# A change to a kernel

A Trainium2 kernel in Tile. Each change is traced through the code before it is run; then its result is given, and at the end why.

## The inputs

From the reference program:

~~~python
D_MODEL = 1024
BATCH = 1
SEQ = 256
DEPTH = 2
GRID_W = 64
Q_BLOCK = 128
HEAD_DIM = 64
ROPE_THETA = 10000.0
RMS_EPS = 1e-6
LN_EPS = 1e-5
A_HEADS = 4
A_KV_HEADS = 2
B_HEADS = 4
NA_WIN_H = 8
NA_WIN_W = 16
C_HEADS = 4
C_NOPE = 64
C_ROPE = 32
C_V = 64
C_Q_RANK = 192
C_KV_RANK = 128
D_CH = 256
CONV_W = 31
N_BRANCH = 4
MIX_W = 256
D_FF = 2816
N_EXPERTS = 8
TOP_K = 2
D_FF_EXPERT = 3584
ALPHA = (2 * DEPTH) ** 0.25
BETA = (8 * DEPTH) ** -0.25
D_IN = ((A_HEADS + 2 * A_KV_HEADS) * HEAD_DIM + 3 * B_HEADS * HEAD_DIM
        + C_Q_RANK + C_KV_RANK + C_ROPE + 2 * D_CH + N_BRANCH * D_MODEL)
kernel_name = 'hybrid_gated_encoder_block'
~~~

The reference program's inputs, by name, type and shape:

~~~text
x: float32 [1, 256, 1024]
ln_in_g: float32 [1024]
ln_in_b: float32 [1024]
w_in: float32 [2, 1024, 6240]
a_q_norm: float32 [2, 64]
a_k_norm: float32 [2, 64]
b_rpb: float32 [2, 4, 15, 31]
c_q_norm: float32 [2, 192]
c_kv_norm: float32 [2, 128]
c_w_uq: float32 [2, 192, 384]
c_w_ukv: float32 [2, 128, 512]
d_conv_w: float32 [2, 31, 1, 256]
d_conv_b: float32 [2, 256]
d_ln_g: float32 [2, 256]
d_ln_b: float32 [2, 256]
w_branch: float32 [2, 4, 256, 1024]
w_out: float32 [2, 1024, 1024]
ln_mix_g: float32 [2, 1024]
ln_mix_b: float32 [2, 1024]
ffn_w1: float32 [1, 1024, 2816]
ffn_w3: float32 [1, 1024, 2816]
ffn_w2: float32 [1, 2816, 1024]
moe_router: float32 [1, 1024, 8]
moe_w1: float32 [1, 8, 1024, 3584]
moe_w3: float32 [1, 8, 1024, 3584]
moe_w2: float32 [1, 8, 3584, 1024]
ln_ffn_g: float32 [2, 1024]
ln_ffn_b: float32 [2, 1024]
~~~

## The kernel

This version passes the check below. Parts that the changes do not touch are left out, as marked.

~~~python
import math
from contextlib import ExitStack, nullcontext
import numpy as np
import concourse.bass as bass
import concourse.tile as tile
from concourse import mybir
from concourse.bass import ds
from concourse.masks import make_identity
F32 = mybir.dt.float32
F32R = mybir.dt.float32r
BF16 = mybir.dt.bfloat16
I32 = mybir.dt.int32
# ... lines 13 to 15 left out
AX = mybir.AxisListType
PSUM = bass.MemoryType.PSUM
D = 1024
S = 256
DEPTH = 2
GRID_W = 64
FF = 2816
NE = 8
FFE = 3584
NU = 42
ALPHA = (2 * DEPTH) ** 0.25
LN_EPS = 1e-5
RMS_EPS = 1e-6
CONV = 31
# ... lines 30 to 38 stand in the diff
    seq = []
    for l in range(DEPTH):
        for c, n in (("A", 2048), ("Bqk", 2048)):
            seq += [((c, l, u), n) for u in range(2)]
        seq.append((("Bv", l, 0), 2048))
        seq += [(("C", l, u), 1408) for u in range(2)]
        seq += [(("glu", l, u), 2048) for u in range(2)]
        for n in range(4):
            seq += [(("gate", l, n, h, u), 2048) for h in range(2) for u in range(2)]
            seq.append((("branch", l, n), 2048))
        seq += [(("out", l, h, u), 2048) for h in range(2) for u in range(2)]
        if l == 0:
            seq += [(("f1", j, u), 2048) for j in range(FF // 256) for u in range(2)]
            seq += [(("f2", j), 2048) for j in range(FF // 256)]
    place, off = {}, 0
    for k, n in seq:
        place[k] = (off, n)
        off += 128 * n
    return place, off
PLACE, PRE = _units()
def trunk(tc, A, out):
    nc = tc.nc
    ctx = ExitStack()
    pool = lambda name, **kw: ctx.enter_context(tc.tile_pool(name=name, **kw))
    cst = pool("cst", bufs=1)
    rawp = pool("raw", bufs=4)
# ... lines 65 to 70 stand in the diff
    sps = pool("sps", bufs=2, space=PSUM)
    trp = pool("trp", bufs=2, space=PSUM)
    def f(ap):
        return ap.bitcast(F32)
    def load_gb(i):
        g = lnp.tile([128, 2 * D], F32, name="gb")
        src = A["lnp"]
        nc.sync.dma_start(g, bass.AP(tensor=src.tensor, offset=src.offset + i * 2 * D, ap=[[0, 128], [1, 2 * D]]))
        return g.rearrange("p (a d) -> p a d", a=2)
    x_in = xp.tile([128, 2, D], F32, name="x")
    for t in range(2):
        nc.sync.dma_start(x_in[:, t], A["x"][t * 128:(t + 1) * 128, :])
    gb0 = load_gb(0)
# ... lines 84 to 91 stand in the diff
        raw = (pool or rawp).tile([128, 2048], F32, name="raw", tag=tag, **({"bufs": bufs} if bufs else {}))
        for i in range(parts):
            c = slice(i * n // parts, (i + 1) * n // parts)
            nc.sync.dma_start(raw[:, c], src[:, c])
        return raw
    def split(raw, n=2048):
        w = Split(n)
        for h in range(2):
            w.half(raw, h)
        return w
    class Split:
# ... lines 103 to 109 stand in the diff
            (eng or nc.vector).tensor_tensor(wl, raw[:, h * self.n:(h + 1) * self.n], f(wh), op=ALU.subtract)
        def half(self, raw, h, eng=None):
            self.high(raw, h)
            self.low(raw, h, eng)
        def at(self, a, n):
            h, a = divmod(a, self.n)
            return [w[:, a:a + n] for w in self.w[h]]
    later, ahead = [], []
    def unit(*key):
        for _ in range(5):
            if later:
                later.pop(0)()
        if ahead:
            ahead.pop(0)()
        off, n = PLACE[key]
        src = A["wpre"]
        return split(fetch(bass.AP(tensor=src.tensor, offset=src.offset + off, ap=[[n, 128], [1, n]]), n=n), n)
    def hilo(hi, lo, src, eng=None):
        nc.scalar.activation(hi, src, AF.Copy)
        (eng or nc.vector).tensor_tensor(lo, src, f(hi), op=ALU.subtract)
    def mm3(ps, ops, start, stop):
        n = len(ops)
        for q, (i, j) in enumerate(((0, 2), (0, 3), (1, 2))):
            for k, o in enumerate(ops):
                nc.tensor.matmul(ps, o[i], o[j], start=start and q == 0 and k == 0, stop=stop and q == 2 and k == n - 1)
    def rsqrt(out, var, scale, eps):
        n = out.shape[-1]
        if scale is None:
            nc.vector.tensor_scalar(out, var, eps, None, op0=ALU.add)
        else:
            nc.vector.tensor_scalar(out, var, scale, eps, op0=ALU.mult, op1=ALU.add)
# ... lines 141 to 152 left out
    def scaled(xn, gb, mean, rs):
        for h in range(2):
            c = slice(h * 512, (h + 1) * 512)
            nc.vector.scalar_tensor_tensor(xn[:, c], xn[:, c], mean, gb[:, 0, c],
                                           op0=ALU.subtract, op1=ALU.mult)
            nc.vector.scalar_tensor_tensor(xn[:, c], xn[:, c], rs, gb[:, 1, c],
                                           op0=ALU.mult, op1=ALU.add)
    class NormOfSums:
        def __init__(self, xn, gb):
            self.xn, self.gb = xn, gb
            self.half = [slice(h * 512, (h + 1) * 512) for h in range(2)]
# ... lines 164 to 185 left out
    class Residual:
        def __init__(self, x, ps, gb):
            self.x, self.ps, self.gb, self.xn, self.st = x, ps, gb, None, {}
        def half(self, t, h):
            c = slice(h * 512, (h + 1) * 512)
            xn = self.xn[:, t, c]
            nc.vector.scalar_tensor_tensor(xn, self.x[t][:, c], ALPHA, self.ps[t][h], op0=ALU.mult, op1=ALU.add)
            nc.vector.bn_stats(self.st[t][:, h], xn)
# ... lines 194 to 204 left out
    def spin(ps, n):
        for _ in range(n):
            nc.tensor.matmul(ps, ident, ident, start=True, stop=True)
    def transposed(t, src, idle=0):
        for j in range(2):
            ps = trp.tile([128, 4, 128], F32, name="tr")
# ... lines 211 to 216 left out
    def gemm_tok(keys, n, by_tile=False):
        ps = [mm.tile([128, 512], F32, name="mm") for _ in range(2)]
        per = 8 // len(keys)
        todo = []
        for u, key in enumerate(keys):
            w = unit(*key)
            todo += [(t, u, w) for t in range(2)]
            if not by_tile:
                part(todo, ps, per, n, False)
                todo = []
        part(sorted(todo, key=lambda a: a[0]), ps, per, n)
        return ps
    def part(todo, ps, per, n, by_tile=True):
        for h in (None,) if by_tile else (0, 1):
            for t, u, w in todo:
                for g in (h,) if h is not None else (0, 1):
                    ops = []
# ... lines 234 to 237 left out
    def gemm_feat(keys):
        ps = [mm.tile([128, 2, 128], F32, name="mm") for _ in range(4)]
        for u, key in enumerate(keys):
            w = unit(*key)
            for h in range(2):
                for b in range(4):
                    ops = []
# ... lines 245 to 258 left out
    def blocks(i, *shapes):
        z, off, out = zp.tile([128, 2048], F32, name="z", tag=f"z{i}"), 0, []
        for p, a, n in shapes:
            out.append(z[:p, off:off + a * n].rearrange("p (a n) -> p a n", a=a))
            off += a * n
        return out
# ... lines 265 to 289 left out
                ptp = trp.tile([128, 2, S], F32, name="tr")
# ... lines 291 to 294 left out
            yp = trp.tile([128, S], F32, name="tr")
# ... lines 296 to 299 left out
    def mixer(l, xs, gb):
        x = []
        with tc.tile_pool(name=f"mix{l}", bufs=1, reuse_waits="tile") as mp:
            with tc.manual_schedule() if l == 0 else nullcontext():
                pa = [mm.tile([128, 512], F32, name="mm") for _ in range(2)]
# ... lines 305 to 344 left out
                ps = trp.tile([128, 3, 128], F32, name="tr")
# ... lines 346 to 359 left out
            pc = gemm_tok([("C", l, 0), ("C", l, 1)], 352)
# ... lines 361 to 371 left out
                ps = trp.tile([128, 3, 128], F32, name="tr")
# ... lines 373 to 383 left out
                pq = mm.tile([128, 512], F32, name="mm")
                pk = mm.tile([128, 512], F32, name="mm")
# ... lines 386 to 409 left out
                    ps = trp.tile([128, 4, 128], F32, name="tr")
# ... lines 411 to 437 left out
            for n in range(4):
# ... lines 439 to 444 left out
                        ps = trp.tile([128, S], F32, name="tr")
# ... lines 446 to 455 left out
                        ps = trp.tile([128, S], F32, name="tr")
# ... lines 457 to 462 left out
                gate = []
                for h in range(2):
                    pg = gemm_tok([("gate", l, n, h, 0), ("gate", l, n, h, 1)], 512)
                    g = mp.tile([128, 2, 512], F32, name="gate", bufs=3)
# ... lines 467 to 478 left out
                for t in range(2):
                    for h in range(2):
                        ps = mm.tile([128, 512], F32, name="mm")
                        ops = []
# ... lines 483 to 485 left out
                        mm3(ps, ops, True, True)
                        c = slice(h * 512, (h + 1) * 512)
                        if n == 0:
                            nc.vector.tensor_tensor(merged[:, t, c], ps, gate[h][:, t], op=ALU.mult)
                        else:
                            nc.vector.tensor_tensor(gate[h][:, t], ps, gate[h][:, t], op=ALU.mult)
                            nc.vector.tensor_tensor(merged[:, t, c], merged[:, t, c], gate[h][:, t], op=ALU.add)
# ... lines 493 to 496 left out
    def swiglu(fp, ps):
        s = fp.tile([128, 256], F32, name="fs", bufs=2)
        nc.scalar.activation(s, ps[:, 0:256], AF.Silu)
        nc.vector.tensor_tensor(s, ps[:, 256:512], s, op=ALU.mult)
        return s
    def ffn(xs, gb):
        with tc.tile_pool(name="ffn", bufs=1, reuse_waits="tile") as fp:
            x = []
            for t in range(2):
                x.append(xs(t))
                transposed(t, x[t], 2)
            gt = gb()
            nj = FF // 256
            hh, hl = [], []
            z, = blocks(0, (128, 4, 512))
            for j in range(nj):
                ps = gemm_tok([("f1", j, 0), ("f1", j, 1)], 512)
                tr = trp.tile([128, 2, S], F32, name="tr")
                for t in range(2):
                    s = swiglu(fp, ps[t])
                    for i in range(2):
                        nc.tensor.transpose(tr[:, i, t * 128:(t + 1) * 128], s[:, i * 128:(i + 1) * 128], ident)
                if j < 2:
                    a, b = (z[:, i].bitcast(F32R).rearrange("p (t s) -> p t s", t=2) for i in (2 * j, 2 * j + 1))
                else:
                    a = fp.tile([128, 2, S], F32R, name="hh", bufs=nj - 2)
                    b = fp.tile([128, 2, S], F32R, name="hl", bufs=nj - 2)
                hilo(a, b, tr)
                hh.append(a)
                hl.append(b)
            po = [[mm.tile([128, 512], F32, name="mm") for _ in range(2)] for _ in range(2)]
            def second(j, t, w, k):
                tt = slice(t * 128, (t + 1) * 128)
                for h in range(2):
                    mm3(po[t][h], [(hh[j][:, k, tt], hl[j][:, k, tt], *w.at(k * D + h * 512, 512))],
                        j == 0 and k == 0, j == nj - 1 and k == 1)
            for j in range(nj - 2):
                w = unit("f2", j)
                for k, t in ((0, 0), (0, 1), (1, 0), (1, 1)):
                    second(j, t, w, k)
            ws = [(j, unit("f2", j)) for j in (nj - 2, nj - 1)]
            for t in range(2):
                for j, w in ws:
# ... lines 540 to 596 stand in the diff
            top = ep.tile(sh, F32, name="top")
            idx = ep.tile([128, 2, 8], U32, name="idx")
# ... lines 599 to 605 stand in the diff
                    ps = trp.tile([128, 4, 128], F32, name="tr")
                    for i in range(4):
                        k = 4 * j + i
                        nc.tensor.transpose(ps[:, i], x[t][:, k * 128:(k + 1) * 128], ident)
                    copies[j](xT[:, t, 4 * j:4 * j + 4], ps)
                for j in range(2):
# ... lines 612 to 618 stand in the diff
                lg = ep.tile([128, NE], F32, name="lg", bufs=2)
                nc.scalar.activation(lg, lp, AF.Copy)
                return lg
            def two(t, lg):
                nc.vector.max(top[:, t], lg)
                nc.vector.max_index(idx[:, t], top[:, t], lg)
                nc.vector.tensor_tensor(oh2[:, t], iota[:, None, 0:NE].to_broadcast([128, 2, NE]),
                                        idx[:, t, 0:2, None].to_broadcast([128, 2, NE]), op=ALU.is_equal)
                nc.vector.tensor_tensor(selb[:, t], oh2[:, t, 0], oh2[:, t, 1], op=ALU.add)
                if t:
                    nc.tensor.matmul(pp[:, 1], tri[:, 1], selb[:, 0], start=True, stop=False)
                nc.tensor.matmul(pp[:, t], tri[:, 0], selb[:, t], start=t == 0, stop=True)
# ... lines 631 to 843 stand in the diff
                for t in range(2):
                    for h in range(2):
                        c = norms[t].finish(h)
                        nc.sync.dma_start(out[t * 128:(t + 1) * 128, c], acc[t][:, c])
    def first(t):
        if t == 0:
            st_in[:] = [stats(x_in[:, i]) for i in range(2)]
        scaled(x_in[:, t], gb0, *st_in[t])
        return x_in[:, t]
    st_in = []
    xs = first
# ... lines 855 to 859 left out
    ctx.close()
def _halves(n):
    return np.concatenate([np.arange(0, n, 2), np.arange(1, n, 2)])
def _constants():
    def table(rot):
        t = np.arange(S)
# ... lines 866 to 869 left out
        ang = np.concatenate([row[:, None] * inv, col[:, None] * inv], axis=-1).astype(np.float32)
        return np.cos(ang).astype(np.float32), np.sin(ang).astype(np.float32)
    kc = np.zeros((128, K_N), np.float32)
    for rot, c0, s0 in ((64, K_CA, K_SA), (32, K_CC, K_SC)):
        cos, sin = table(rot)
        for t in range(2):
            r = slice(t * 128, (t + 1) * 128)
            kc[:, c0 + t * rot:c0 + (t + 1) * rot] = np.concatenate([cos[r], cos[r]], axis=1)
            kc[:, s0 + t * rot:s0 + (t + 1) * rot] = np.concatenate([-sin[r], sin[r]], axis=1)
    kc[:, K_IO:K_IO + 128] = np.arange(128, dtype=np.float32)[None, :]
    return kc
def _layout(inp):
# ... lines 882 to 889 left out
    for key, (off, n) in PLACE.items():
        kind = key[0]
        if kind in ("A", "Bqk", "C", "glu"):
            _, l, u = key
            rows = w_in[l, u * 512:(u + 1) * 512]
            if kind == "A":
                blk = rows[:, colA]
            elif kind == "C":
# ... lines 898 to 900 left out
        elif kind == "Bv":
            blk = w_in[key[1]][:, 1024:1280]
        elif kind == "gate":
            _, l, b, h, u = key
            c = 2144 + b * D + h * 512
            blk = w_in[l, u * 512:(u + 1) * 512, c:c + 512]
        elif kind == "branch":
            blk = w_br[key[1], key[2]]
            if key[2] == 0:
                blk = blk[np.concatenate([h * 64 + np.arange(64) for h in (0, 2, 1, 3)])]
        elif kind == "out":
            _, l, h, u = key
            blk = w_out[l, u * 512:(u + 1) * 512, h * 512:(h + 1) * 512]
        elif kind == "f1":
            _, j, u = key
            r, c = slice(u * 512, (u + 1) * 512), slice(j * 256, (j + 1) * 256)
            blk = np.concatenate([f1[r, c], f3[r, c]], axis=1)
        else:
            blk = f2[key[1] * 256:(key[1] + 1) * 256]
# ... lines 920 to 931 stand in the diff
    cvw, cvb = np.asarray(inp["d_conv_w"]), np.asarray(inp["d_conv_b"])
    dg, db = np.asarray(inp["d_ln_g"]), np.asarray(inp["d_ln_b"])
    for l in range(DEPTH):
        for h in range(4):
            sm[l, :, h * 64:(h + 1) * 64] = aq[l]
        for h in range(2):
            sm[l, :, 256 + h * 64:256 + (h + 1) * 64] = ak[l]
        sm[l, :, SM_CQ] = cq[l, :128]
        sm[l, :64, SM_CQ + 1] = cq[l, 128:]
        sm[l, :, SM_CKV] = ckv[l]
        for c in range(2):
            r = slice(c * 128, (c + 1) * 128)
# ... lines 944 to 955 left out
    rows = S // GRID_W
    tok = np.arange(S)
# ... lines 958 to 962 left out
    bias = np.full((DEPTH, 4, S, S), -1.0e30, np.float32)
    qi, ki = np.nonzero(ok)
    bias[:, :, qi, ki] = rpb[:, :, dr[qi, ki], dc[qi, ki]]
    biasB = bias.reshape(DEPTH, 4, 2, 128, S).transpose(0, 1, 3, 2, 4)
    lnp = np.stack([np.stack([np.asarray(inp[n + "_g"])[l] if l is not None else np.asarray(inp[n + "_g"]),
                              np.asarray(inp[n + "_b"])[l] if l is not None else np.asarray(inp[n + "_b"])])
                    for n, l in (("ln_in", None), ("ln_mix", 0), ("ln_ffn", 0), ("ln_mix", 1), ("ln_ffn", 1))]).reshape(-1, 2 * D)
    router = np.asarray(inp["moe_router"])[0].reshape(8, 128, NE).transpose(1, 0, 2)
    arrays = {"x": np.asarray(inp["x"])[0], "wpre": wpre, "wmoe": wmoe, "sm": sm, "cw": cw, "biasB": biasB,
              "lnp": lnp, "router": router, "kc": _constants()}
    return {k: np.ascontiguousarray(v) for k, v in arrays.items()}
def kernel(**inputs):
# ... lines 975 to 980 left out
    out = nc.dram_tensor("y", (S, D), F32, kind="ExternalOutput").ap()
# ... lines 982 to 984 left out
    return r.results[0]["y"].reshape(1, S, D)
~~~

## The check

Each version is built for the chip and then run in the instruction-level simulator with its race detector on. The run must end, and the outputs must be finite and agree with the reference within bounds. A version can fail by a data race, a semaphore race, a deadlock, NaN or inf, wrong values, a read of memory that it has not written, or a refusal by the build. The simulator fills memory that was never written with NaN and refuses most reads of bytes that still belong to an earlier tile. Tile gives a tile its slot at its first write; tiles of one tag take their slots in the order in which the code first writes them, while other ready work may be reordered; a deadlock over slots is found when the kernel is built.

## Change 1, to the kernel above

~~~diff
--- before.py
+++ after.py
@@ -30,9 +30,8 @@
 PAD = CONV // 2
 CAP = 128
 NZ = 7
-LAG = 2
 NW = 5
-NR2 = 2
+NR2 = 1
 SM_G, SM_CQ, SM_CKV, SM_CW, SM_CB, SM_LG, SM_LB, SM_N = 0, 384, 386, 387, 449, 451, 453, 455
 K_CA, K_SA, K_CC, K_SC, K_IO, K_N = 0, 128, 256, 320, 384, 512
 def _units():
@@ -65,6 +64,7 @@
     wp = pool("w", bufs=NW)
     xp = pool("x", bufs=2)
     lnp = pool("ln", bufs=1)
+    xhp = pool("xhl", bufs=1)
     zp = pool("z", bufs=1)
     small = pool("small", bufs=2)
     mm = pool("mm", bufs=4, space=PSUM)
@@ -84,8 +84,8 @@
     iota = cst.tile([128, 128], F32, name="iota")
     ident = cst.tile([128, 128], F32, name="ident")
     make_identity(nc, ident)
-    xh = cst.tile([128, 2, 8, 128], F32R, name="xh")
-    xl = cst.tile([128, 2, 8, 128], F32R, name="xl")
+    xh = xhp.tile([128, 2, 8, 128], F32R, name="xh")
+    xl = xhp.tile([128, 2, 8, 128], F32R, name="xl")
     nhalf = cst.tile([128, 16], F32, name="nhalf")
     nc.vector.memset(nhalf, -0.5)
     def fetch(src, pool=None, tag="raw", bufs=None, n=2048, parts=1):
@@ -103,7 +103,8 @@
         def __init__(self, n=2048):
             self.n, self.w = n // 2, []
         def high(self, raw, h):
-            self.w.append([wp.tile([128, 1024], F32R, name=k)[:, :self.n] for k in ("wh", "wl")])
+            w = wp.tile([128, 2, 1024], F32R, name="w")
+            self.w.append([w[:, i, :self.n] for i in range(2)])
             nc.scalar.activation(self.w[h][0], raw[:, h * self.n:(h + 1) * self.n], AF.Copy)
         def low(self, raw, h, eng=None):
             wh, wl = self.w[h]
@@ -540,57 +541,80 @@
                     for k in range(2):
                         second(j, t, w, k)
             return Residual(x, po, gt)
-    order = []
-    for j in range(FFE // 256 + LAG):
-        order += [2 * j, 2 * j + 1] * (j < FFE // 256) + [28 + j - LAG] * (j >= LAG)
     moe_raw = []
+    PE = mybir.EngineType.PE
     def moe_fetch(n):
-        return fetch(A["wmoe"][0, order[n]], zp, f"z{n}")
+        return fetch(A["wmoe"][0, n], zp, f"z{n}")
+    def second_tasks(b):
+        nk = FFE // 128
+        seq = []
+        if b == 1:
+            for k in range(nk):
+                seq += [(k, h, 0, (k + 2 * h) % 4) for h in range(2)]
+        elif b == 2:
+            for k in range(nk):
+                seq += [(k, h, r, (r + 2 * (h + k)) % 4) for h in range(2) for r in range(2)]
+        elif b == 3:
+            for k in range(0, nk, 2):
+                seq += [(k, 0, 0, 0), (k, 0, 1, 1), (k, 0, 2, 2), (k, 1, 2, 3),
+                        (k + 1, 0, 0, 0), (k, 1, 0, 1), (k, 1, 1, 2), (k + 1, 0, 1, 3),
+                        (k + 1, 1, 1, 0), (k + 1, 1, 0, 1), (k + 1, 0, 2, 2), (k + 1, 1, 2, 3)]
+        else:
+            for k in range(nk):
+                seq += [(k, h, r, r) for h in range(2) for r in range(4)]
+        at = {}
+        for i, (k, h, r, q) in enumerate(seq):
+            at.setdefault((h, q), []).append(i)
+        first = {v[0] for v in at.values()}
+        last = {v[-1] for v in at.values()}
+        return [(*t, i in first, i in last) for i, t in enumerate(seq)]
+    TASKS = {b: second_tasks(b) for b in range(1, 5)}
+    BINS = {b: [[next(r for _, h_, r, q_, _, _ in TASKS[b] if (h_, q_) == (h, q)) for q in range(4)] for h in range(2)]
+            for b in TASKS}
     def moe(xs, gb):
         with tc.tile_pool(name="moe", bufs=1, reuse_waits="tile") as ep:
-            nj = FFE // 256
             src = A["wmoe"]
             ready = {}
             count = [0]
-            places = [(zp, f"z{n}", None) for n in range(NZ)] + [(rawp, "raw", None)] * 4 + [(ep, "raw2", NR2)] * NR2
-            first_places = list(places)
+            places = [(zp, f"z{n}", None) for n in range(NZ)] + [(rawp, "raw", None)] * 4
+            places += [(xhp, "xh", None), (xhp, "xl", None)]
+            places += [(wp, "w", None)] * NW + [(ep, "raw2", NR2)] * NR2
+            early = NZ + 4
+            first_places = [p for p in places]
             places[1:1] = [(lnp, "gb", None), (xp, "x", None)]
             ring = len(places)
-            def prefetch(i, p, tag, n):
-                ready[0, order[i]] = fetch(src[0, order[i]], p, tag, n)
+            order = []
+            for e in range(NE):
+                order += [(e, n) for n in range(8)] + [(e - 1, n) for n in (40, 41) if e]
+                order += [(e, n) for n in range(8, 40)]
+                order += [(e, n) for n in (40, 41) if e == NE - 1]
+            nxt = [0]
+            def fetch_next():
+                n = nxt[0]
+                nxt[0] += 1
+                e, i = order[n]
+                if n < NZ:
+                    ready[e, i] = moe_raw[n]
+                elif n < len(first_places):
+                    ready[e, i] = fetch(src[e, i], *first_places[n])
+                else:
+                    if places[count[0] % ring][1] == "gb" and n > len(order) - 40:
+                        count[0] += 1
+                    ready[e, i] = fetch(src[e, i], *places[count[0] % ring], parts=2 if n >= len(order) - 2 else 1)
+                    count[0] += 1
             def block(e, i):
-                if (e, i) in ready:
-                    return ready.pop((e, i))
-                late = e * NU + order.index(i) - NE * NU
-                if places[count[0] % ring][1] == "gb" and late > -36:
-                    count[0] += 1
-                raw = fetch(src[e, i], *places[count[0] % ring], parts=2 if late >= -2 else 1)
-                count[0] += 1
-                return raw
-            for n in range(NZ, ring - 2):
-                prefetch(n, *first_places[n])
-            prefetch(len(first_places), ep, "ey", None)
-            for n in range(NZ):
-                ready[0, order[n]] = moe_raw[n]
-            first_parts = []
-            steps = [(e, i) for e in range(NE) for i in order]
-            raws, parts = {}, {}
-            def high(n, h):
-                if h == 0:
-                    raws[n], parts[n] = block(*steps[n]), Split()
-                parts[n].high(raws[n], h)
-            def low(n, h, eng=None):
-                parts[n].low(raws[n], h, eng)
-            def half(q, eng=None):
-                high(q // 2, q % 2)
-                low(q // 2, q % 2, eng)
+                while (e, i) not in ready:
+                    fetch_next()
+                return ready.pop((e, i))
+            for n in range(early):
+                fetch_next()
             rt = ep.tile([128, 8, NE], F32, name="rt")
             nc.sync.dma_start(rt, A["router"])
             tri = ep.tile([128, 2, 128], BF16, name="tri")
             nc.vector.memset(tri, 1.0)
             nc.gpsimd.affine_select(tri[:, 0], tri[:, 0], pattern=[[1, 128]], compare_op=ALU.is_gt, fill=0.0,
                                     base=0, channel_multiplier=-1)
-            xT = ep.tile([128, 2, 8, 128], F32, name="rxT", tag="xe")
+            xT = ep.tile([128, 2, 8, 128], F32, name="rxT", tag="ey")
             sh = [128, 2, NE]
             pos = ep.tile(sh, F32, name="pos")
             selb = ep.tile(sh, BF16, name="selb")
@@ -599,7 +623,6 @@
             oh2 = ep.tile([128, 2, 2, NE], F32, name="oh2")
             pp = sps.tile([128, 2, NE], F32, name="s")
             x, lps = [], []
-            flat = lambda a, t: a[:, t].rearrange("p k c -> p (k c)")
             def logits(t, copies):
                 lps.append(sps.tile([NE, 128], F32, name="s"))
                 for j in range(2):
@@ -612,7 +635,7 @@
                     for k in range(4 * j, 4 * j + 4):
                         nc.tensor.matmul(lps[t], rt[:, k], xT[:, t, k], start=k == 0, stop=k == 7)
             def by_token(t):
-                lgT = ep.tile([NE, 128], F32, name="lgT", tag="fs", bufs=2)
+                lgT = ep.tile([NE, 128], F32, name="lgT", tag="fs", bufs=4)
                 nc.scalar.activation(lgT, lps[t], AF.Copy)
                 lp = trp.tile([128, NE], F32, name="tr")
                 nc.tensor.transpose(lp, lgT, ident[0:NE, 0:NE])
@@ -631,213 +654,260 @@
             def place(t):
                 nc.vector.scalar_tensor_tensor(pos[:, t], pp[:, t], 1.0, selb[:, t], op0=ALU.add, op1=ALU.mult)
             def places_of(e, off, oh=None, ts=(0, 1)):
-                oh = ep.tile([128, 2, 256], F32R, name="ohe") if oh is None else oh
+                oh = ep.tile([128, 2, 128], F32, name="oh", bufs=2) if oh is None else oh
                 for t in ts:
-                    for i in range(2):
-                        nc.vector.tensor_scalar(oh[:, t, i * 128:(i + 1) * 128], iota, off + 1.0,
-                                                pos[:, t, e + i:e + i + 1], op0=ALU.add, op1=ALU.is_equal)
+                    nc.vector.tensor_scalar(oh[:, t], iota, off + 1.0, pos[:, t, e:e + 1], op0=ALU.add, op1=ALU.is_equal)
                 return oh
-            pw = mm.tile([128, 512], F32, name="mm")
+            def gather(oh):
+                xe = ep.tile([128, 8, 128], F32, name="xe", bufs=2)
+                for j in range(2):
+                    ps = trp.tile([128, 4, 128], F32, name="tr")
+                    for i in range(4):
+                        k = 4 * j + i
+                        for t in range(2):
+                            nc.tensor.matmul(ps[:, i], x[t][:, k * 128:(k + 1) * 128], oh[:, t], start=t == 0, stop=t == 1)
+                    if j:
+                        nc.scalar.activation(xe[:, 4:8], ps, AF.Copy)
+                    else:
+                        nc.vector.tensor_copy(xe[:, 0:4], ps)
+                return xe
             scopy = lambda dst, src: nc.scalar.activation(dst, src, AF.Copy)
+            most = ep.tile([128, 1], F32, name="most")
+            mosti = ep.tile([128, 1], I32, name="mosti")
+            arm = ep.tile([128, NE], F32, name="arm")
+            armi = ep.tile([128, NE], I32, name="armi")
+            cnt = ep.tile([128, NE], F32, name="cnt")
             region = ExitStack()
             region.enter_context(tc.manual_schedule())
-            half(0)
             for t in range(2):
                 xs.begin(t)
-            high(0, 1)
-            high(1, 0)
             x.append(xs(0))
             x.append(xs(1))
-            scopy(flat(xh, 0), x[0])
             logits(0, (scopy, scopy))
             lg0 = by_token(0)
             logits(1, (scopy, nc.vector.tensor_copy))
-            nc.vector.tensor_tensor(flat(xl, 0), x[0], f(flat(xh, 0)), op=ALU.subtract)
             two(0, lg0)
-            spin(pw[:, 0:128], 2)
             place(0)
             oh = places_of(0, 0, ts=(0,))
-            scopy(flat(xh, 1), x[1])
             lg1 = by_token(1)
-            low(0, 1)
-            spin(pw[:, 0:128], 2)
             two(1, lg1)
-            spin(pw[:, 0:128], 2)
             place(1)
             places_of(0, 0, oh, (1,))
-            nc.vector.tensor_tensor(flat(xl, 1), x[1], f(flat(xh, 1)), op=ALU.subtract)
-            low(1, 0)
-            for q in range(3, NW):
-                half(q)
+            pc = sps.tile([128, NE], F32, name="s")
             for t in range(2):
-                nc.scalar.mul(x[t], x[t], ALPHA)
+                nc.tensor.matmul(pc, tri[:, 1], selb[:, t], start=t == 0, stop=t == 1)
+            nc.vector.tensor_copy(cnt, pc)
+            nc.vector.tensor_scalar(arm, cnt, 32.5, None, op0=ALU.is_gt)
+            for c in (64.5, 96.5):
+                nc.vector.scalar_tensor_tensor(arm, cnt, c, arm, op0=ALU.is_gt, op1=ALU.add)
+            nc.vector.tensor_copy(armi, arm)
+            nc.vector.tensor_reduce(most, cnt, axis=AX.X, op=ALU.max)
+            nc.vector.tensor_copy(mosti, most)
+            xe = gather(oh)
             gate = ep.tile(sh, F32, name="egate")
             w2 = ep.tile([128, 2], F32, name="rw2")
             w1 = ep.tile([128, 2], F32, name="rw1")
-            acc = x
             sums = ep.tile([128, 2, 2], F32, name="sums")
-            def weights(*_):
-                nc.vector.tensor_scalar(w1, w2, 1.0, None, op0=ALU.add)
-                nc.vector.reciprocal(w1, w1)
-                nc.vector.tensor_tensor(w2, w2, w1, op=ALU.mult)
-                for t in range(2):
-                    nc.vector.tensor_scalar(gate[:, t], oh2[:, t, 0], w1[:, t:t + 1], None, op0=ALU.mult)
-                    nc.vector.scalar_tensor_tensor(gate[:, t], oh2[:, t, 1], w2[:, t:t + 1], gate[:, t],
-                                                   op0=ALU.mult, op1=ALU.add)
-            def gather(xe, oh, ks):
-                for k in ks:
-                    ps = mm.tile([128, 2, 256], F32, name="mm")
-                    for b, a in enumerate((xh, xl)):
-                        for t in range(2):
-                            nc.tensor.matmul(ps[:, b], a[:, t, k], oh[:, t], start=t == 0, stop=t == 1)
-                    if k % 2:
-                        nc.scalar.activation(xe[:, k], ps, AF.Copy)
-                    else:
-                        nc.vector.tensor_copy(xe[:, k], ps)
-            new_xe = lambda: ep.tile([128, 8, 2, 256], F32R, name="xe")
+            acc = [ep.tile([128, D], F32, name="acc", bufs=2) for _ in range(2)]
+            nc.vector.tensor_tensor(w2, top[:, :, 1], top[:, :, 0], op=ALU.subtract)
+            nc.scalar.activation(w2, w2, AF.Exp)
+            nc.vector.tensor_scalar(w1, w2, 1.0, None, op0=ALU.add)
+            nc.vector.reciprocal(w1, w1)
+            nc.vector.tensor_tensor(w2, w2, w1, op=ALU.mult)
+            for t in range(2):
+                nc.vector.tensor_scalar(gate[:, t], oh2[:, t, 0], w1[:, t:t + 1], None, op0=ALU.mult)
+                nc.vector.scalar_tensor_tensor(gate[:, t], oh2[:, t, 1], w2[:, t:t + 1], gate[:, t],
+                                               op0=ALU.mult, op1=ALU.add)
+            for t in range(2):
+                nc.scalar.mul(acc[t], x[t], ALPHA)
+            region.close()
+            _, sel = nc.values_load_multi_w_load_instructions(armi[0:1, 0:NE], engines=[PE], min_val=0, max_val=3)
+            over = nc.values_load(mosti[0:1, 0:1], min_val=0, max_val=S)
             class Expert:
                 def __init__(self, e, oh, xe, inner=False):
                     self.e, self.oh, self.xe, self.inner = e, oh, xe, inner
-                    self.s0 = (e % 2) * 128
-                    self.ps, self.s, self.h, self.py = {}, {}, {}, None
-                def first(self, j, u, w):
-                    if u == 0:
-                        self.ps[j] = mm.tile([128, 512], F32, name="mm")
-                    c = slice(self.s0, self.s0 + 128)
-                    for h in range(2):
-                        ops = []
-                        for i in range(2 * h, 2 * h + 2):
-                            k = 4 * u + i
-                            ops.append((self.xe[:, k, 0, c], self.xe[:, k, 1, c], *w.at(i * 512, 512)))
-                        mm3(self.ps[j], ops, u == 0 and h == 0, u == 1 and h == 1)
-                def act(self, j):
-                    self.s[j] = swiglu(ep, self.ps.pop(j))
-                def turn(self, j):
-                    s = self.s.pop(j)
-                    tr = trp.tile([128, 2, 128], F32, name="tr")
-                    for i in range(2):
-                        nc.tensor.transpose(tr[:, i], s[:, i * 128:(i + 1) * 128], ident)
-                    h = ep.tile([128, 2, 2, 128], F32R, name="eh", bufs=3)
-                    hilo(h[:, 0], h[:, 1], tr)
-                    self.h[j] = h
-                def turn_places(self):
-                    tr = trp.tile([128, 2, 128], F32, name="tr")
-                    for t in range(2):
-                        nc.tensor.transpose(tr[:, t], f(self.oh[:, t, self.s0:self.s0 + 128]), ident)
-                    self.ohT = (zp if self.inner else ep).tile([128, 2, 128], F32R, name="ohT",
-                                                               tag=f"z{NZ - 1}" if self.inner else "ohT")
-                    nc.scalar.activation(self.ohT, tr, AF.Copy)
-                def second(self, j, w):
-                    if j == 0:
-                        self.py = [sps.tile([128, 512], F32, name="s") for _ in range(2)]
-                    h = self.h.pop(j)
-                    for k in range(2):
-                        for half in range(2):
-                            mm3(self.py[half], [(h[:, 0, k], h[:, 1, k], *w.at(k * D + half * 512, 512))],
-                                j == 0 and k == 0, j == nj - 1 and k == 1)
+                    self.ps, self.s, self.tr, self.h, self.w, self.py = {}, {}, {}, {}, {}, None
+                def blocks(self, *ns):
+                    for n in ns:
+                        if self.inner:
+                            self.w[n] = fetch(src[self.e, n], zp, f"z{n % NZ}")
+                        else:
+                            self.w[n] = block(self.e, n)
+                def arms(self, *fns):
+                    if self.inner:
+                        for fn in fns:
+                            fn(4)
+                    else:
+                        for a in tc.Switch({PE: sel[self.e]}, 4):
+                            for fn in fns:
+                                fn(a + 1)
+                def quad_places(self, q):
+                    self.ps[q] = [mm.tile([128, 512], F32, name="mm") for _ in range(4 if q < 3 else 2)]
+                def quad(self, q, lo=0, hi=8):
+                    def products(b):
+                        for k in range(lo, hi):
+                            if q < 3:
+                                w = self.w[8 * q + k]
+                                todo = [(self.ps[q][r][32 * c:32 * c + 32], r, w[:, c * 512:(c + 1) * 512])
+                                        for r in range(b) for c in range(4)]
+                            else:
+                                w = self.w[24 + k // 2]
+                                o = k % 2 * 1024
+                                todo = []
+                                for r in range(b):
+                                    for c in range(2):
+                                        g = 2 * (r % 2) + c
+                                        todo.append((self.ps[q][r // 2][32 * g:32 * g + 32], r,
+                                                     w[:, o + c * 512:o + (c + 1) * 512]))
+                            for ps, r, wc in todo:
+                                nc.tensor.matmul(ps, self.xe[:, k, 32 * r:32 * r + 32], wc, start=k == 0, stop=k == 7)
+                    return products
+                def act(self, q):
+                    self.s[q] = []
+                    for ps in self.ps.pop(q):
+                        s = ep.tile([128, 256], F32, name="fs", bufs=4)
+                        nc.scalar.activation(s, ps[:, 0:256], AF.Silu)
+                        nc.vector.tensor_tensor(s, ps[:, 256:512], s, op=ALU.mult)
+                        self.s[q].append(s)
+                def turn_places(self, q):
+                    self.tr[q] = [trp.tile([128, 2, 2, 128], F32, name="tr") for _ in range(2 if q < 3 else 1)]
+                def turn(self, q):
+                    def products(b):
+                        for r in range(b if q < 3 else (b + 1) // 2):
+                            for i in range(2):
+                                nc.tensor.transpose(self.tr[q][r // 2][:, r % 2, i], self.s[q][r][:, i * 128:(i + 1) * 128],
+                                                    ident)
+                    return products
+                def turned(self, q):
+                    self.s.pop(q)
+                    self.h[q] = []
+                    for i, tr in enumerate(self.tr.pop(q)):
+                        h = ep.tile([128, 2, 2, 128], F32, name="eh", bufs=4)
+                        if i:
+                            nc.vector.tensor_copy(h, tr)
+                        else:
+                            nc.scalar.activation(h, tr, AF.Copy)
+                        self.h[q].append(h)
+                def second_places(self):
+                    self.py = [sps.tile([128, 512], F32, name="s") for _ in range(2)]
+                def second(self, q):
+                    def products(b):
+                        n = 8 if q < 3 else 4
+                        for k, half, r, g, first, last in TASKS[b]:
+                            if not 8 * q <= k < 8 * q + n:
+                                continue
+                            c, f_ = k // 2 % 4, k % 2
+                            if q < 3:
+                                i, cc = r, 32 * c
+                            else:
+                                i, cc = r // 2, 32 * (2 * (r % 2) + c)
+                            w = self.w[28 + k // 2]
+                            o = f_ * D + half * 512
+                            nc.tensor.matmul(self.py[half][32 * g:32 * g + 32],
+                                             self.h[q][i // 2][:, i % 2, f_, cc:cc + 32], w[:, o:o + 512],
+                                             start=first, stop=last)
+                    return products
+                def where_places(self):
+                    self.wtr = trp.tile([128, 2, 2, 128], F32, name="tr")
+                def where(self, b):
+                    for half in range(2):
+                        for t in range(2):
+                            for g in range(4):
+                                r = BINS[b][half][g]
+                                nc.tensor.matmul(self.wtr[32 * g:32 * g + 32, half, t], self.oh[:, t, 32 * r:32 * r + 32],
+                                                 ident, start=True, stop=True)
+                def wheres(self):
+                    self.ohT = ep.tile([128, 2, 2, 128], F32R, name="ohT")
+                    nc.scalar.activation(self.ohT, self.wtr, AF.Copy)
                 def evacuate(self):
-                    inner = self.inner
-                    self.y = ep.tile([128, 2, D], F32R, name="ey", tag="raw2" if inner else "ey", **({"bufs": NR2} if inner else {}))
+                    self.y = ep.tile([128, 2, D], F32R, name="ey", tag="ey")
                     for h in range(2):
                         c = slice(h * 512, (h + 1) * 512)
                         hilo(self.y[:, 0, c], self.y[:, 1, c], self.py[h])
                 def add(self, *parts):
                     for t, h in parts or ((0, 0), (0, 1), (1, 0), (1, 1)):
                         c = slice(h * 512, (h + 1) * 512)
-                        ps = mm.tile([128, 512], F32, name="mm")
-                        nc.tensor.matmul(ps, self.ohT[:, t], self.y[:, 0, c], start=True, stop=False)
-                        nc.tensor.matmul(ps, self.ohT[:, t], self.y[:, 1, c], start=False, stop=True)
+                        ps = trp.tile([128, 512], F32, name="tr")
+                        nc.tensor.matmul(ps, self.ohT[:, h, t], self.y[:, 0, c], start=True, stop=False)
+                        nc.tensor.matmul(ps, self.ohT[:, h, t], self.y[:, 1, c], start=False, stop=True)
                         nc.vector.scalar_tensor_tensor(acc[t][:, c], ps, gate[:, t, self.e:self.e + 1], acc[t][:, c],
                                                        op0=ALU.mult, op1=ALU.add, accum_out=sums[:, t, h:h + 1])
-            xe = new_xe()
-            nc.vector.tensor_tensor(w2, top[:, :, 1], top[:, :, 0], op=ALU.subtract)
-            nc.scalar.activation(w2, w2, AF.Exp)
-            gather(xe, oh, range(8))
-            weights()
-            region.close()
-            pc = sps.tile([128, NE], F32, name="s")
-            for t in range(2):
-                nc.tensor.matmul(pc, tri[:, 1], selb[:, t], start=t == 0, stop=t == 1)
-            most = ep.tile([128, 1], F32, name="most")
-            nc.vector.tensor_reduce(most, pc, axis=AX.X, op=ALU.max)
-            mosti = ep.tile([128, 1], I32, name="mosti")
-            nc.vector.tensor_copy(mosti, most)
-            over = nc.values_load(mosti[0:1, 0:1], min_val=0, max_val=S)
-            after = {}
-            def at(n, fn, *args):
-                after.setdefault(n, []).append((fn, args))
-            def next_pair(e):
-                box[0] = (places_of(e, 0), None)
-            def next_xe(ks):
-                o, x2 = box[0]
-                if x2 is None:
-                    x2 = new_xe()
-                    box[0] = (o, x2)
-                gather(x2, o, ks)
-            box = [None]
-            ex, done = {}, NW
-            n0 = len(order)
             with tc.manual_schedule():
-                for n, (e, i) in enumerate(steps):
-                    if n % n0 == 0:
-                        if e % 2 == 0 and e:
-                            oh, xe = box[0]
-                        ex[e] = Expert(e, oh, xe)
-                        at(n + 4, ex[e].turn_places) if e == 0 else None
-                        if e:
-                            p = ex.pop(e - 1)
-                            for q, a in enumerate(((0, 0), (0, 1), (1, 0), (1, 1))):
-                                at(n + 1 + q, p.add, a)
-                            at(n + 4, ex[e].turn_places)
-                        if e % 2 and e + 1 < NE:
-                            at(n + 8, next_pair, e + 1)
-                            at(n + n0 - 3, next_xe, (0, 1, 2))
-                            at(n + n0 - 2, next_xe, (3, 4, 5))
-                            at(n + n0 - 1, next_xe, (6, 7))
-                    x_ = ex[e]
-                    if i < 28:
-                        x_.first(i // 2, i % 2, parts.pop(n))
-                        if i % 2:
-                            x_.act(i // 2)
-                            at(n + (2 if i < 27 else 1), x_.turn, i // 2)
-                    else:
-                        x_.second(i - 28, parts.pop(n))
-                        if i == NU - 1:
-                            x_.evacuate()
-                    if i == 28 + nj - 3:
-                        for fn, args in after.pop(n, ()):
-                            fn(*args)
-                    end = min(done + 2, 2 * n + 2 + NW, 2 * len(steps), 2 * n + 6 if (e, i) == (NE - 1, 26) else 9999)
-                    while done < end:
-                        half(done)
-                        done += 1
-                    for fn, args in after.pop(n, ()):
-                        fn(*args)
-                    if n == len(steps) - 20:
+                last = None
+                for e in range(NE + 1):
+                    x_ = None
+                    if e < NE:
+                        x_ = Expert(e, oh, xe)
+                        x_.blocks(*range(8))
+                        x_.quad_places(0)
+                        x_.arms(x_.quad(0))
+                    if last:
+                        last.blocks(40, 41)
+                        last.arms(last.second(3))
+                        last.evacuate()
+                    if e == NE:
+                        break
+                    x_.act(0)
+                    if e + 1 < NE:
+                        oh = places_of(e + 1, 0)
+                    x_.blocks(*range(8, 16))
+                    x_.quad_places(1)
+                    x_.turn_places(0)
+                    x_.arms(x_.quad(1), x_.turn(0))
+                    x_.turned(0)
+                    x_.act(1)
+                    if last:
+                        last.add()
+                    x_.second_places()
+                    x_.blocks(*range(16, 24), *range(28, 32))
+                    x_.quad_places(2)
+                    x_.turn_places(1)
+                    x_.arms(x_.quad(2), x_.turn(1), x_.second(0))
+                    x_.turned(1)
+                    x_.act(2)
+                    if e + 1 < NE:
+                        xe = gather(oh)
+                    x_.blocks(*range(24, 28), *range(32, 36))
+                    x_.quad_places(3)
+                    x_.turn_places(2)
+                    x_.arms(x_.quad(3), x_.turn(2), x_.second(1))
+                    x_.turned(2)
+                    x_.act(3)
+                    x_.blocks(*range(36, 40))
+                    x_.turn_places(3)
+                    x_.where_places()
+                    x_.arms(x_.where, x_.second(2), x_.turn(3))
+                    x_.turned(3)
+                    x_.wheres()
+                    if e == NE - 1:
                         gt = gb()
-                ex[NE - 1].add((0, 0), (0, 1))
+                    last = x_
+                last.add((0, 0), (0, 1))
                 with tc.If(over > CAP):
-                    for g in range(0, NE, 2):
-                        oh, xe = places_of(g, CAP), new_xe()
-                        gather(xe, oh, range(8))
-                        for e in (g, g + 1):
-                            x_ = Expert(e, oh, xe, inner=True)
-                            x_.turn_places()
-                            for i in order:
-                                w = split(fetch(src[e, i], zp, f"z{i % (NZ - 1)}"))
-                                if i < 28:
-                                    x_.first(i // 2, i % 2, w)
-                                    if i % 2:
-                                        x_.act(i // 2)
-                                        x_.turn(i // 2)
-                                else:
-                                    x_.second(i - 28, w)
-                            x_.evacuate()
-                            x_.add()
+                    for e in range(NE):
+                        oh = places_of(e, CAP)
+                        x_ = Expert(e, oh, gather(oh), inner=True)
+                        x_.where_places()
+                        x_.where(4)
+                        x_.wheres()
+                        x_.second_places()
+                        for q in range(4):
+                            x_.quad_places(q)
+                            for k in range(8 if q < 3 else 4):
+                                x_.blocks(8 * q + k)
+                                x_.quad(q, *((k, k + 1) if q < 3 else (2 * k, 2 * k + 2)))(4)
+                            x_.act(q)
+                            x_.turn_places(q)
+                            x_.turn(q)(4)
+                            x_.turned(q)
+                            x_.blocks(*range(28 + 4 * q, 28 + 4 * q + (4 if q < 3 else 2)))
+                            x_.second(q)(4)
+                        x_.evacuate()
+                        x_.add()
             with tc.manual_schedule():
                 norms = [NormOfSums(acc[t], gt) for t in range(2)]
                 norms[0].spread(sums[:, 0])
-                ex[NE - 1].add((1, 0), (1, 1))
+                last.add((1, 0), (1, 1))
                 norms[1].spread(sums[:, 1])
                 for t in range(2):
                     norms[t].gain()
@@ -920,12 +990,13 @@
         kt = blk.shape[0] // 128
         wpre[off:off + 128 * n] = blk.reshape(kt, 128, -1).transpose(1, 0, 2).reshape(-1)
     m1, m3, m2 = (np.asarray(inp[k])[0] for k in ("moe_w1", "moe_w3", "moe_w2"))
-    nj = FFE // 256
     wmoe = np.empty((NE, NU, 128, 2048), np.float32)
-    g = wmoe[:, :28].reshape(NE, nj, 2, 128, 4, 2, 256)
+    g = wmoe[:, :24].reshape(NE, 3, 8, 128, 4, 2, 256)
+    g3 = wmoe[:, 24:28].reshape(NE, 4, 128, 2, 2, 2, 256)
     for i, m in enumerate((m1, m3)):
-        g[:, :, :, :, :, i, :] = m.reshape(NE, 2, 4, 128, nj, 256).transpose(0, 4, 1, 3, 2, 5)
-    wmoe[:, 28:] = m2.reshape(NE, nj, 2, 128, D).transpose(0, 1, 3, 2, 4).reshape(NE, nj, 128, 2048)
+        g[:, :, :, :, :, i] = m[:, :, :3072].reshape(NE, 8, 128, 3, 4, 256).transpose(0, 3, 1, 2, 4, 5)
+        g3[:, :, :, :, :, i] = m[:, :, 3072:].reshape(NE, 4, 2, 128, 2, 256).transpose(0, 1, 3, 2, 4, 5)
+    wmoe[:, 28:] = m2.reshape(NE, 14, 2, 128, D).transpose(0, 1, 3, 2, 4).reshape(NE, 14, 128, 2048)
     sm = np.zeros((DEPTH, 128, SM_N), np.float32)
     aq, ak = np.asarray(inp["a_q_norm"])[:, hv], np.asarray(inp["a_k_norm"])[:, hv]
     cq, ckv = np.asarray(inp["c_q_norm"]), np.asarray(inp["c_kv_norm"])
~~~

### Trace

1. The diff, in order.
   - Constants: `LAG` is removed and `NR2 = 1`, so tag `raw2` has one slot.
   - Pools: `xh`/`xl` move from `cst` to `xhp`. `wh`+`wl` become one tile `w`, `[128, 2, 1024]`, `NW = 5` slots.
   - `moe_fetch`, `second_tasks`, `BINS`: weights come in natural block order, with task lists for 1 to 4 groups of 32 slots.
   - Places: 7 z + 4 raw + xh + xl + 5 w + 1 raw2 = 19, then `gb` and `x` make a ring of 21.
   - Router: `rxT` takes tag `ey`, `lgT` takes `fs` with 4 slots, and `arm`/`armi` are new.
   - `Expert`: PE-only `tc.Switch` arms. Tags are `mm` (4 banks), `tr` (2), `s` (2), `fs` (4), `eh` (4).
   - `_layout`: `wmoe` gets a new block layout.

2. Space. A `w` slot is 2·1024·4 = 8192 bytes, five of them 40960, the same as five `wh` and five `wl` at 4096 each. In `ep` the large tags were raw2 16 + ey 8 + xe 16 + ohe 2 + fs 2 + eh 6 + ohT 1 = 51 KiB. They are now raw2 8 + ey 8 + xe 8 + oh 2 + fs 4 + eh 8 + ohT 2 + acc 8 = 48 KiB. The new small tiles are tens of bytes each. Growth is not a concern.

3. Weight layout. `g` is (8, 3, 8, 128, 4, 2, 256): block 8q+k holds input rows 128k, four chunks c, and w1 then w3. `m[:, :, :3072]` becomes (8, 8, 128, 3, 4, 256) and transposes to (8, 3, 8, 128, 4, 256), matching `g[:, :, :, :, :, i]`. For the tail, 512 columns give (8, 4, 128, 2, 2, 256), matching `g3`. The reader uses `w[:, c * 512:(c + 1) * 512]` and `o = k % 2 * 1024`, which agree. Block 28+k//2 with `o = f_ * D + half * 512` agrees with m2.

4. Task bins. Must one (half, g) always carry one r?
   - b=1: r is 0 throughout.
   - b=2: g = r or r+2.
   - b=3, half 0: g0→r0, g1→r1, g2→r2, g3→r1. Half 1: g0→r1, g1→r0, g2→r1, g3→r2.
   - b=4: r = g.

   For b=3 a pair of k has 12 tasks, each (k, h, r) once. `where` places the same r in the same rows, so `add` sums the partial bins of one slot. Filtering by `8 * q <= k < 8 * q + n` preserves order, so `first` and `last` fall right.

5. PSUM flags. `self.py[half][32 * g:32 * g + 32]` are four separate quadrants of a bank. The Trainium skill's PSUM page says a first matmul clears bits over the bank by the quadrants it writes, so four groups in four quadrants do not clear each other. K is 128, so the row tile is the same for all and row-tile collision does not arise. Every quadrant of `py` is written for every b, because k runs over 28 values.

6. Operand dtypes. `xe`, `h`, `w` and `oh` are F32 on both sides of their matmuls; `ohT` and `y` are both F32R. Outputs are at most 512 F32 columns, starting at partitions 0, 32, 64 or 96. No mixed pair is found.

7. Ring deadlock. Fetch n beyond the first cycle generally reuses the place of fetch n−21.
   - Group `quad(2)`, `second(0)` needs blocks 16..23 and 28..31. Requesting 28 also fetches 24..27, so the span is 16 blocks.
   - The next group uses 24..27 and 32..35, a span of 12.
   - Blocks (e−1, 40) and (e−1, 41) sit after (e, 7) and are used directly after `quad(0)`.

   All spans are below 21, so no group waits on a fetch that waits on it. `gb` is skipped for `n > len(order) - 40`, before `gt = gb()`.

8. Slots in the router. `lps[0]` and `lps[1]` are read by `by_token`. `pp` is first written in `two(0)`, after `lps[0]` is freed; `pc` follows `lps[1]`. Two `s` slots suffice. `rxT` in tag `ey` ends before the first `evacuate`.

9. Slots in the loop. `quad_places` takes four `mm` tiles, two for quad 3, and the earlier ones are read first. `turn_places` takes both `tr` slots, emptied by `turned` before `add` or `gather`. `wtr` plus the single tail `tr` makes two. `eh` takes two tiles per quad, one for quad 3, and each is read within the next two groups. Slots alone give no cycle.

10. Which bytes of `ps` does an arm write? In `quad` for q<3, `todo` has `self.ps[q][r]` with `for r in range(b)`. Arm a runs `fn(a + 1)`. For b=2 it writes `ps[0]` and `ps[1]`, and `ps[2]`, `ps[3]` get no matmul. Outside the switch, `act` runs `for ps in self.ps.pop(q)` over all four, with `nc.scalar.activation(s, ps[:, 0:256], AF.Silu)` and `tensor_tensor(s, ps[:, 256:512], ...)`. Is b below 4 actually taken? There are 256·2 = 512 assignments over 8 experts, so the mean count is 64. If every expert had b=4, each would need at least 97 assignments, 776 in total. Some expert therefore takes b≤3, whatever the data. At its first quad, `ps[3]` is read without a write to that tile.

11. Does something else write those bytes first? `quad_places` only calls `mm.tile`; it has no memset. The bank holds an earlier `mm` tile's data, such as the last mixer's outputs or the preceding quad's products. It is finite, so a plain never-written NaN is not expected. The values would also be harmless: `second` takes only r<b, each transpose in `turn` below b is used alone, and the unused `s` tiles are dropped. The check, however, refuses a read of bytes that still belong to an earlier tile, and `act` makes that read.

12. The same happens in `tr`. `turn` writes `self.tr[q][r // 2]` for r<b. With b≤2, `tr[1]` is not written, and with b=3 its second half is not. `turned` runs `for i, tr in enumerate(self.tr.pop(q))` and copies each whole tile into `h`. In the tail with b=1, `ps[3][0]` has only partitions 0..63 written, and `act` reads 128.

13. Could the build already object, or could the arms race? The release of a slot first written inside an arm, and the matching of PE semaphore counts at the join of arms, lie in `tc.Switch`, whose code is not printed. The Trainium skill does not say. No verdict is drawn from it. Lexically arm 4 writes every byte, so a build-time view of the reads may be satisfied, and the stale read would appear only when the simulator takes a smaller arm.

14. Forecast. Layout, bins, ring and slots close. What remains is the unconditional evacuation of `ps` and `tr` after conditional writes. It must occur on any data, because some expert has b≤3, and it is met in that expert's first `act`. Numerically the stale part is discarded, so if ownership is not enforced across the arms of the switch, the version could pass. With the stated refusal of reads from an earlier tile's bytes, the likeliest first failure is that read.

Verdict before the run: it reads memory that it has not written, or goes out of bounds (chance of passing: 42 in 100).

### Result

The version deadlocked.

~~~text
DeadlockException: Deadlock detected!
Tile ohT_21876 (needed by I-21834, BassTileConditionalBlock from kernel.py::886) is waiting for a slot of tag 'ohT' (without tag= or offset=, a tile's tag is its name) of pool 'moe' (bufs=1); all of that tag's slots are held by ohT_21730.
If the tiles on a line above must be live at the same time, raise bufs= for their tag or give some of them another tag.
  line 1053, in kernel: with tile.TileContext(nc) as tc:
~~~

## Trying a fix

The message says that the conditional block at line 886, `with tc.If(over > CAP):`, needs ohT_21876 while ohT_21730 holds the only `ohT` slot of pool `moe`. The holder is expert 7's `ohT`: `last.add((0, 0), (0, 1))` stands before the block, but `last.add((1, 0), (1, 1))` reads it after. The block's first inner `wheres` therefore waits for a read that comes after the block. Change 1 set this off by dropping the `self.inner` choice of `z{NZ - 1}`. It made the same slip in `evacuate`: `y` in the one-slot `ey` replaces the inner `raw2`. This repair gives both inner tiles other slots and keeps the inner fetches off z6. Restoring those places keeps the split `add` and adds no space.

~~~diff
--- before.py
+++ after.py
@@ -731,5 +731,5 @@
                     for n in ns:
                         if self.inner:
-                            self.w[n] = fetch(src[self.e, n], zp, f"z{n % NZ}")
+                            self.w[n] = fetch(src[self.e, n], zp, f"z{n % (NZ - 1)}")
                         else:
                             self.w[n] = block(self.e, n)
@@ -818,8 +818,10 @@
                                                  ident, start=True, stop=True)
                 def wheres(self):
-                    self.ohT = ep.tile([128, 2, 2, 128], F32R, name="ohT")
+                    self.ohT = (zp if self.inner else ep).tile([128, 2, 2, 128], F32R, name="ohT",
+                                                               tag=f"z{NZ - 1}" if self.inner else "ohT")
                     nc.scalar.activation(self.ohT, self.wtr, AF.Copy)
                 def evacuate(self):
-                    self.y = ep.tile([128, 2, D], F32R, name="ey", tag="ey")
+                    inner = self.inner
+                    self.y = ep.tile([128, 2, D], F32R, name="ey", tag="raw2" if inner else "ey", **({"bufs": NR2} if inner else {}))
                     for h in range(2):
                         c = slice(h * 512, (h + 1) * 512)
~~~

Inner `ohT` takes 2048 bytes of the 8192-byte z6, and inner `y` exactly fills the one `raw2` slot, whose last weight block is read before the block. At most four inner weight blocks are needed together, and z0 to z5 hold them. Nothing the conditional block needs is then held by a tile read after it. The remaining risk is a hidden fault: `act` and `turned` read whole PSUM tiles that smaller arms write only in part. Chance of passing: 66 in 100.

The patched version read memory that it had not written, or went out of bounds.

~~~text
RuntimeError: Attempt to read data for psum tensor mm_5622 (id: 264) accessed memory that's potentially conflicting with
  - mm_5286 (line 219, 
~~~

### A second try, on top of the first

The build no longer deadlocks, so the first fault is gone and one that it hid shows. The message, cut after `line 219,`, says that a read of PSUM tensor mm_5622 meets bytes that may still belong to mm_5286. Line 219 is the `mm` line of `gemm_tok`. The reader is likely the first `act`: `quad` writes `self.ps[q][r]` only for r below b, but `act` reads every tile whole. With b=3 the fourth bank keeps the tile of an earlier `gemm_tok`. The arm calls of change 1 set this off. `turned` has the same slip: it copies both `tr` tiles, and `turn` fills r below b. In the tail b=1 writes 64 partitions of `ps[3][0]`. This repair writes both kinds of tile before the switch; `quad_places` and `turn_places` cover every arm and the tail.

~~~diff
--- before.py
+++ after.py
@@ -744,4 +744,6 @@
                 def quad_places(self, q):
                     self.ps[q] = [mm.tile([128, 512], F32, name="mm") for _ in range(4 if q < 3 else 2)]
+                    for ps in self.ps[q]:
+                        nc.vector.memset(ps, 0.0)
                 def quad(self, q, lo=0, hi=8):
                     def products(b):
@@ -772,4 +774,6 @@
                 def turn_places(self, q):
                     self.tr[q] = [trp.tile([128, 2, 2, 128], F32, name="tr") for _ in range(2 if q < 3 else 1)]
+                    for tr in self.tr[q]:
+                        nc.vector.memset(tr, 0.0)
                 def turn(self, q):
                     def products(b):
~~~

Each `ps` and `tr` tile is now whole before the arms, so any b leaves products or zeros. The first product into each region has `start` set, so the zeros do not enter a sum. `py` and `wtr` are filled by every arm and need nothing. Slots now pass at the memset, after the earlier `act`, `turned`, `add` or `gather` reads in the code, so no cycle should arise. Left open are the semaphores across the switch arms and a third hidden fault. Chance of passing: 70 in 100.

The patched version passed the check.

The run confirms that the patched version builds and passes; it was not run on a chip. The inner tags cure the deadlock and keep the split `add`. The memsets cure the unwritten reads. In the tail with an odd b, `turn` does pass 64 unwritten partitions of one tile through its transposes, but they land in columns that `second` does not read, so with the finite leftovers of step 11 the memsets change no result and serve only the check. They add VectorE writes that the arms must wait for. They are broader than needed: for q<3 every arm writes `ps[0]` whole, and the inner experts' direct calls with `(4)` fill all their tiles. No run tested the inner `y` edit alone.

## Why change 1 failed

A Tile `If` is scheduled as one unit, so it must get a slot for its inner tiles before it starts. The last `add` cannot move ahead of it, since its matmuls, which read `ohT`, first write `tr` tiles that come after the inner `tr` tiles in the code. The kernel before the change was protected by separate inner tags for `ohT` and `ey`.

The second rule is the check's: bytes of a reused slot belong to the earlier tile until the new tile writes them, even if the values read are later dropped. Before the change no expert product depended on a switch.

On a chip. The build stops while the instructions are being ordered, so no program exists and nothing reaches a chip.

The trace in hindsight. No step visited the overflow branch's tags. Step 9 ends "Slots alone give no cycle" after tracing the main loop only, and step 14 repeats that slots close. Step 1 did not list the removal of `tag=f"z{NZ - 1}" if self.inner else "ohT"` or of the inner `raw2` tag for `ey`. Step 2 counted the bytes of `ohT` without asking who holds the single slot. No step checked whether the inner experts run after every outer tile is dead.

The fault of steps 10 to 12 was real: once the deadlock was gone, the run refused a read of an `mm` tile over an earlier tile's bytes, as step 11 argued. No run reached the `tr` reads of step 12 unmended. The count in step 10 holds: 8 · 97 = 776 exceeds 512. The forecast still named the wrong first failure: it missed the deadlock, and one found at build comes before any simulated read. Step 11 also says that the unused `s` tiles are dropped, but in the tail with an odd b one tile is half unwritten and is still transposed.

To carry over. When a change drops a separate tag for tiles made inside a Tile `If`, check whether an outer tile of the shared single-slot tag is still read after that `If`.
